# A change to a kernel

A Trainium2 kernel in raw Bass. Each change is traced through the code before it is run; then its result is given, and at the end why.

## The inputs

From the reference program:

~~~python
D_MODEL = 1024
BATCH = 1
SEQ = 256
DEPTH = 2
D_MIX = D_MODEL
SSD_INNER = D_MIX // 2
SSD_HEAD_DIM = 64
SSD_HEADS = SSD_INNER // SSD_HEAD_DIM
SSD_GROUPS = 2
SSD_STATE = 128
SSD_CONV = 4
SSD_CHUNK = 128
SSD_XBC = SSD_INNER + 2 * SSD_GROUPS * SSD_STATE
POOL_WIDTH = D_MIX // 4
POOL_GROUPS = 4
POOL_GROUP_DIM = POOL_WIDTH // POOL_GROUPS
ATTN_WIDTH = D_MIX - SSD_INNER - POOL_WIDTH
ATTN_HEAD_DIM = 64
ATTN_HEADS = ATTN_WIDTH // ATTN_HEAD_DIM
ROPE_DIM = ATTN_HEAD_DIM // 4
ROPE_THETA = 500000.0
MOBA_BLOCK = 256
MOBA_TOPK = 3
MOBA_QCHUNK = 64
D_FF = 2816
RMS_EPS = 1e-6
OFF_Z = 0
OFF_XBC = OFF_Z + SSD_INNER
OFF_DT = OFF_XBC + SSD_XBC
OFF_POOL = OFF_DT + SSD_HEADS
OFF_Q = OFF_POOL + POOL_WIDTH
OFF_K = OFF_Q + ATTN_WIDTH
OFF_V = OFF_K + ATTN_WIDTH
IN_COLS = OFF_V + ATTN_WIDTH
GRID_W = 64
CTX_LEN = 256
HEAD_DIM = 64
N_HEADS_A = 8
N_KV_A = 2
N_HEADS_B = 8
N_KV_B = 2
G_A = N_HEADS_A // N_KV_A
G_B = N_HEADS_B // N_KV_B
QA = N_HEADS_A * HEAD_DIM
def setup_inputs(seed=0):
    out = dict(first_inputs(seed))
    for name, value in second_inputs(seed + 1).items():
        if name != "x":
            out[name + "_2"] = value
    return out
def setup_inputs(seed=0):
    import zlib
    import numpy as np
    out = dict(_drawn_inputs(seed))
    spreads = {}
    factors = {'conv_b': 4.274,
     'ctx_2': 6.201,
     'ada_b_2': 4.182,
     'norm1_g_2': 3.318,
     'norm2_g_2': 3.616,
     'qnorm_a_2': 8.0,
     'knorm_a_2': 8.0,
     'qnorm_b_2': 8.0,
     'knorm_b_2': 8.0,
     'sink_b_2': 8.0}
    for name, (base, spread) in spreads.items():
        noise = np.random.default_rng([zlib.crc32(name.encode()), seed]).standard_normal(out[name].shape)
        drawn = base * np.exp(spread * noise) if base else spread * noise
        out[name] = jnp.asarray(drawn.astype(out[name].dtype))
    for name, factor in factors.items():
        out[name] = (out[name] * factor).astype(out[name].dtype)
    return out
~~~

## The kernel

This version passes the check below. Parts that the changes do not touch are left out, as marked.

~~~python
from contextlib import ExitStack, contextmanager
import numpy as np
import concourse.bass as bass
from concourse import mybir
F32 = mybir.dt.float32
F32R = mybir.dt.float32r
ACT = mybir.ActivationFunctionType
ALU = mybir.AluOpType
AX = mybir.AxisListType.X
P = 128
S = 256
NT = S // P
D = 1024
KD = D // P
DEPTH = 2
# ... lines 16 to 18 left out
FC = 256
FB = FC // P
N1 = F1 // FC
NX = FE // FC
NM = NE * NX
GC = 512
PIECE = 2048
# ... lines 26 to 28 left out
OFF_XBC, OFF_DT, OFF_U, OFF_Q, OFF_K, OFF_V = 512, 1536, 1544, 1800, 2056, 2312
# ... lines 30 to 42 left out
PER_TURN = {'act_ff1': {'a_done': 2,
             'a_free': 2,
# ... lines 45 to 50 left out
 'act_ff2': {'a_done': 2,
             'a_free': 2,
# ... lines 53 to 58 left out
 'act_ffn': {'a_done': 2,
             'a_free': 2,
# ... lines 61 to 66 left out
 'dve_ff1': {'ada_bias0': 16,
# ... lines 68 to 72 left out
             'hi': 6,
# ... lines 74 to 76 left out
 'dve_ff2': {'ada_bias0': 16,
# ... lines 78 to 82 left out
             'hi': 6,
# ... lines 84 to 86 left out
 'dve_ffn': {'hi': 6, 'ht_hi': 2, 'sg0': 2, 'sg1': 2},
# ... lines 88 to 109 left out
    def loop(self, engine, label, turns, start=0):
        before = dict(self.count)
# ... lines 112 to 115 left out
        per = {k: v - before.get(k, 0) for k, v in self.count.items() if v != before.get(k, 0)}
# ... lines 117 to 121 left out
    of = {"W": iter([(r, j) for r in range(NWIDE) for j in range(NX)]), "M": iter([(MID, j) for j in range(NX)]),
          "N": iter([(r, j) for r in range(TALL, LAST) for j in range(NX)]), "L": iter([(LAST, j) for j in range(NX)])}
    order = [next(of[kind]) for kind in kinds]
# ... lines 125 to 147 left out
def build(nc, T, out, mods, kept):
    ctx = ExitStack()
    with ctx:
# ... lines 151 to 158 left out
        sem = Sems()
        raw = sb("raw", [P, 3, PIECE])
        a_hi, a_lo = sb("a_hi", [P, 2, 2, PIECE], F32R), sb("a_lo", [P, 2, 2, PIECE], F32R)
# ... lines 162 to 169 left out
        sg = sb("sg", [P, NT, FC])
        hb = sb("hb", [P, NT, FC])
# ... lines 172 to 188 left out
        def over(name, at, shape, dt=F32):
# ... lines 190 to 232 left out
        crow = [raw[0:1, 2, c * GC:(c + 1) * GC] for c in range(2)]
# ... lines 234 to 289 left out
        before, count_to = rpart(0, P), rpart(P, P)
# ... lines 291 to 295 left out
        above, of_rank, times_id = rpart(432, NE, NE), rpart(496, NE, NE), rpart(560, NE, NE)
        by_expert, by_rank = rpart(624, 4, NE), rpart(656, 4, NE)
        sorted_by = rpart(688, 4, NE, NE)
        slot_gate = rpart(944, 8)
        twice = rpart(952, NT, 2, P // 2)
        onehot = [arena[:, ARENA - i * SLOTS - SLOTS:ARENA - i * SLOTS] for i in range(2)]
        assert e_at // 4 + 2 * SLOTS <= ARENA
        yc_hi, yc_lo = xg_hi[:, :, 0:P], xg_lo[:, :, 0:P]
        a2_hi, a2_lo, b2 = x_lo[:, :, 0:P], x_lo[:, :, P:2 * P], x_hi[:, :, 0:P]
        y2_hi, y2_lo = (x[:].rearrange("p k s -> p (k s)").rearrange("p (i n) -> p i n", n=D) for x in (x_hi, x_lo))
        onehot2 = [h[:].rearrange("p b s -> p (b s)")[:, 0:S] for h in (ht_hi, ht_lo)]
        BH = P // 2
        down_hi, down_lo = (d_hi, e_hi), (d_lo, e_lo)
        raws = [raw[:, 0, :], raw[:, 1, :], raw[:, 2, :], xn[:].rearrange("p t n -> p (t n)")]
        def tall(r):
            i = r - TALL
            return CAPS[i], slice(OFFS[i], OFFS[i] + CAPS[i])
        def summed(r):
            return P if r == LAST else CAPS[r - TALL]
        def banks_of(c):
            return 4 + c % 2, 5 - c % 2
        CONV_UNITS = [1024, 2048, 0, 1536, 2560, 512]
        def pair_of(p):
            return p // 8, p // 4 % 2, p % 4
        PAIRS = 16
        def heads_of(p):
            y, t, g = pair_of(p)
            return slice(t * 16 + y * 8 + 2 * g, t * 16 + y * 8 + 2 * g + 2)
        def values_of(u):
            return u // 4, u // 2 % 2, u % 2, (4 if u >= 14 else 6) + u % 2
        def out_of(n, half=None):
            y, t = n // 2, n % 2
            g0, ng = (0, 4) if half is None else (2 * half, 2)
            return slice(4 * y + g0, 4 * y + g0 + ng), slice(t * P, (t + 1) * P), slice(g0 * P, (g0 + ng) * P)
        XT = ((6, 7, 0, 1), (2, 3, 6, 7))
        def turned_x(t, k):
            return psum[:, XT[t][k // 2], (k % 2) * P:(k % 2) * P + P]
        block = ctx.enter_context(nc.Block())
        def colsof(row):
            return row.rearrange("(k p) -> p k", p=P)
        def kview(w):
            return w.rearrange("(k p) n -> p k n", p=P)
        IN_UNITS = [(OFF_DT, 8), (1024, 512), (512, 512), (OFF_U, 512), (OFF_K, 512), (0, 512)]
        @block.sync
        def _(sp):
            seen = Seen()
            def piece(j, src, dst, free=None):
                free = free or f"split{j}"
                sp.wait_ge(sem[free], seen(free))
                sp.sem_inc(sem["past_wait"], 1)
                sp.dma_start(dst, src).then_inc(sem[f"raw{j}"], 16)
            def plain(w, c0, n):
                v = kview(w)
                for j in range(2):
                    dst = raw[:, j, 0:4 * n].rearrange("p (k n) -> p k n", n=n)
                    piece(j, v[:, 4 * j:4 * j + 4, bass.ds(c0, n)], dst)
            def gate_up(wg, wu, c0, free=None):
                for j, w in enumerate((wg, wu)):
                    piece(j, kview(w)[:, :, bass.ds(c0, FC)],
                          raw[:, j, :].rearrange("p (k n) -> p k n", n=FC), free and f"{free}{j}")
            def down(wd, c0):
                piece(2, wd[bass.ds(c0, FC), :].rearrange("(b p) n -> p b n", p=P),
                      raw[:, 2, :].rearrange("p (b n) -> p b n", n=D))
            def ffn(label, wg, wu, wd, after, ada=None, loaded=False, halved=False, free=None):
                if halved:
                    for j in range(2):
                        sp.wait_ge(sem[f"split{j}"], seen(f"split{j}"))
                        for i, w in enumerate((wg, wu)):
                            sp.dma_start(raw[:, j, i * D:(i + 1) * D].rearrange("p (k n) -> p k n", n=FC),
# ... lines 365 to 370 stand in the diff
                            seen(f"split{j}")
                    gate_up(wg, wu, FC)
                if ada is None:
                    with seen.loop(sp, label, N1 - 2) as i:
                        gate_up(wg, wu, i * FC + 2 * FC)
                        down(wd, i * FC)
                else:
# ... lines 378 to 383 stand in the diff
                        for q in range(2):
                            sp.wait_ge(sem[f"ada_acc{q}"], seen(f"ada_acc{q}"))
# ... lines 386 to 396 stand in the diff
                after[1]()
            def layer(l):
                W = {k: T[k][l] for k in ("ff1_w_gate", "ff1_w_up", "ff1_w_down", "w_in", "w_out",
                                          "ff2_w_gate", "ff2_w_up", "ff2_w_down")}
                ffn("sp_ff1", W["ff1_w_gate"], W["ff1_w_up"], W["ff1_w_down"],
                    [lambda: plain(W["w_in"], *IN_UNITS[0]), lambda: plain(W["w_in"], *IN_UNITS[1])],
                    ada=(T["ada_w_2"][l], 0, 1), loaded=l > 0, halved=l == 0)
                for u in IN_UNITS[2:]:
                    plain(W["w_in"], *u)
                plain(W["w_out"], 0, GC)
                for c in range(2):
                    for j in range(2):
                        piece(j, kview(T["ada_w_2"][0])[:, 4 * j:4 * j + 4, bass.ds(l * D + c * GC, GC)],
                              raw[:, j, :].rearrange("p (k n) -> p k n", n=GC), f"ctx_used{j}" if c else None)
                seen("xt_psum", 4 * NT if l == 0 else 8 * NT + 7)
                sp.wait_ge(sem["xt_psum"], seen("xt_psum"))
                sp.sem_inc(sem["past_wait"], 1)
                for j in range(2):
                    sp.dma_start(wo_raw[:, j, :].rearrange("p (k n) -> p k n", n=GC),
                                 kview(W["w_out"])[:, 4 * j:4 * j + 4, GC:2 * GC]).then_inc(sem["last_in"], 16)
                if l + 1 < DEPTH:
                    first = [lambda: gate_up(T["ff1_w_gate"][l + 1], T["ff1_w_up"][l + 1], 0),
                             lambda: gate_up(T["ff1_w_gate"][l + 1], T["ff1_w_up"][l + 1], FC)]
                else:
                    first = [lambda: plain(T["attn_w_in_2"][0], 0, GC), lambda: plain(T["attn_w_in_2"][0], GC, GC)]
                ffn("sp_ff2", W["ff2_w_gate"], W["ff2_w_up"], W["ff2_w_down"], first, ada=(T["ada_w_2"][l], 1, 2), free="ctx_used")
            sp.dma_start(res[:], T["x"][0].rearrange("(t p) n -> p t n", p=P)).then_inc(sem["x_in"], 16)
            for l in range(DEPTH):
                layer(l)
            wi = T["attn_w_in_2"][0]
            plain(wi, 2 * GC, GC)
            plain(wi, 512, 256)
            plain(wi, 1280, 256)
            for c in range(2):
                plain(T["attn_w_out_2"][0], c * GC, GC)
            ffn("sp_ffn", T["ffn_w_gate_2"][0], T["ffn_w_up_2"][0], T["ffn_w_down_2"][0],
                [lambda: plain(T["conv_w_in_2"][0], CONV_UNITS[0], GC),
                 lambda: plain(T["conv_w_in_2"][0], CONV_UNITS[1], GC)])
            for c0 in CONV_UNITS[2:]:
                plain(T["conv_w_in_2"][0], c0, GC)
            for c in range(2):
                plain(T["conv_w_out_2"][0], c * GC, GC)
            plain(T["router_w_2"][0], 0, NE)
            mg, mu = T["moe_w_gate_2"][0], T["moe_w_up_2"][0]
            md = T["moe_w_down_2"][0]
            sp.wait_ge(sem["m_rows"], 1)
            for i, x in enumerate((x_hi, x_lo)):
                sp.dma_start(kept[i], f(x[:])).then_inc(sem["x_kept"], 16)
            sp.wait_ge(sem["m_ids"], 1)
            expert = {}
            for n, (what, c) in enumerate(PIECES):
                r, j = ORDER[c]
                if r not in expert:
                    expert[r] = sp.value_load(ids_int[0:1, r:r + 1], min_val=0, max_val=NE - 1)
                if n == FIRST:
                    sp.wait_ge(sem["m_xg"], KD + KD // 2)
                if BEFORE[n] is not None:
                    sp.wait_ge(sem["m_split"], BEFORE[n] + 1)
                to, arrived = raws[HOME[n]], sem[f"m_raw{HOME[n]}"]
                if n < 2:
                    for i, w in enumerate((mg, mu)):
                        sp.dma_start(to[:, i * D:(i + 1) * D].rearrange("p (k n) -> p k n", n=FC),
                                     kview(w[expert[r]])[:, 4 * n:4 * n + 4, 0:FC]).then_inc(arrived, 16)
                    continue
                if what < 2:
                    w = kview((mg, mu)[what][expert[r]])[:, :, j * FC:(j + 1) * FC]
                    sp.dma_start(to.rearrange("p (k n) -> p k n", n=FC), w).then_inc(arrived, 16)
                else:
                    w = md[expert[r]][j * FC:(j + 1) * FC, :].rearrange("(b p) n -> p b n", p=P)
                    sp.dma_start(to.rearrange("p (b n) -> p b n", n=D), w).then_inc(arrived, 16)
            for t in range(NT):
                for h in range(2):
                    cols = slice(h * 512, h * 512 + 512)
                    sp.wait_ge(sem["final"], 2 * t + h + 1)
                    sp.dma_start(out[0, t * P:(t + 1) * P, cols], res[:, t, cols]).then_inc(sem["stored"], 16)
            sp.wait_ge(sem["stored"], 64)
        @block.gpsimd
        def _(pool):
# ... lines 475 to 527 left out
            def pool_branch(l):
                W = T["pool_w"][l]
                pool.wait_ge(sem["uq_out"], seen("uq_out"))
                pool.sem_inc(sem["past_wait"], 1)
                n = PAD + S
                a, b = uw
                src, dst = a, b
                link(nc.gpsimd.tensor_copy(um[:], a[:, :, PAD:n]))
                for g in range(4):
                    w = 1 << g
                    lo = 2 * w - 1
                    link(nc.gpsimd.tensor_tensor(dst[:, :, lo:n], src[:, :, lo:n], src[:, :, lo - w:n - w], ALU.add))
                    rows = slice(64 * (g % 2), 64 * (g % 2) + 64)
                    c = g // 2
                    link(nc.gpsimd.tensor_tensor(pm[rows, c, :], dst[rows, c, PAD:n],
                                                 rcnt[rows, c, :], ALU.mult))
                    src, dst = dst, src
                nc.gpsimd.tensor_tensor(um[:], pm[:], um[:], ALU.subtract).then_inc(sem["pooled"], 1)
            def mixer_loads(l):
                for dst, src in [(convw, T["conv_w"][l].rearrange("j (c p) -> p j c", p=P)),
                                 (convb, T["conv_b"][l].rearrange("(c p) -> p c", p=P)),
                                 (dskip, bc(T["d_skip"][l])), (dtb, T["dt_bias"][l].unsqueeze(1)),
                                 (alog, T["a_log"][l].unsqueeze(1))] + [
                                 (poolw[64 * (g % 2):64 * (g % 2) + 64, g // 2, 64 * (g % 2):64 * (g % 2) + 64],
                                  T["pool_w"][l, g]) for g in range(4)]:
                    pool.dma_start(dst, src, allow_slow_non_contiguous=True).then_inc(sem["mix_par"], 16)
            for l in range(DEPTH):
                if l == 0:
                    gains_in()
                else:
                    columns([(0, colsof(T["ff1_norm_pre"][l]))])
                row(T["ff1_norm_post"][l])
                mixer_loads(l)
                modulation(l, "pool_ada1", 0)
                columns([(0, colsof(T["mix_norm_pre"][l]))])
                row(T["mix_norm_post"][l])
                for c in range(2):
                    pool.dma_start(crow[c], T["ada_b_2"][0][bass.ds(l * D + c * GC, GC)].unsqueeze(0)).then_inc(sem["ctx_bias"], 16)
                pool_branch(l)
                gains_in()
                pool.dma_start(gcol[:, 0, 0:4], colsof(T["ssd_norm"][l]), allow_slow_non_contiguous=True).then_inc(sem["gain"], 16)
                pool.dma_start(gcol[:, 0, 4:6], colsof(T["pool_scale"][l]), allow_slow_non_contiguous=True).then_inc(sem["gain"], 16)
                nc.gpsimd.memset(gcol[:, 0, 6:8], 1.0).then_inc(sem["gain_one"], 1)
                for c in range(2):
                    if c:
                        columns([(0, colsof(T["ff2_norm_pre"][l]))])
                    pool.wait_ge(sem["ctx_row"], seen("ctx_row", 2))
                    pool.sem_inc(sem["past_wait"], 1)
                    pool.dma_start(M[0, 0, bass.ds(l * D + c * GC, GC)].unsqueeze(0), crow[c]).then_inc(sem["ctx_stored"], 16)
                row(T["ff2_norm_post"][l])
                modulation(l, "pool_ada2", 1)
                pool.wait_ge(sem["ctx_stored"], seen("ctx_stored", 32))
            def part(l, r, i):
                return M[l, r, i * D:(i + 1) * D]
            G1, G2 = T["norm1_g_2"], T["norm2_g_2"]
            columns([(0, colsof(G1[0])), (1, colsof(part(0, 1, 0))), (2, colsof(part(0, 1, 1)))])
            row(part(0, 1, 2))
            load(ctxr, T["ctx_2"][0].rearrange("(t p) n -> p t n", p=P), "ctx_in")
            for dst, src in [(before, T["c_before"]), (count_to, T["c_count"]), (band[:], T["c_band"]),
                             (rope2, T["c_rope2"]), (nsink, bc(T["sink_b_2"][0])),
                             (convw2, T["conv_w_2"][0].rearrange("j (c p) -> p j c", p=P))] + [
                             (qkg[:, i, :], bc(T[n][0])) for i, n in enumerate(
                                 ("qnorm_a_2", "qnorm_b_2", "knorm_a_2", "knorm_b_2"))]:
                load(dst, src, "att_in")
            columns([(0, colsof(G1[0])), (1, colsof(part(0, 0, 0))), (2, colsof(part(0, 0, 1)))])
            pool.wait_ge(sem["att_in"], 16 * 10)
            for y in range(2):
                pool.wait_ge(sem["q_out"], y + 1)
                for t in range(NT):
# ... lines 597 to 602 stand in the diff
                row(part(l, 1, i + 2))
                if (l, i) == (1, 0):
                    seen("x_lo", KD)
            pool.wait_ge(sem["x_kept"], 32)
            pool.wait_ge(sem["m_spread_done"], 1)
            for i, x in enumerate((x_hi, x_lo)):
                pool.dma_start(f(x[:]), kept[i]).then_inc(sem["x_back"], 16)
            pool.wait_ge(sem["x_back"], 32)
        @block.tensor
        def _(pe):
            seen = Seen()
            seen.count.update({"raw0": 16, "raw1": 16, "split0": 1, "split1": 1, "split2": 1, "x_lo": 8, "ada_acc0": 1, "ada_acc1": 1})
            pe.sem_inc(sem["a_done"], 2)
            pe.sem_inc(sem["d_done"], 1)
            par = [0]
            def mm3(o, xh, xl, wh, wl, start, last):
                pe.matmul(o, xh, wh, start=start, stop=False, skip_group_check=True)
                pe.matmul(o, xh, wl, start=False, stop=False, skip_group_check=True)
                return pe.matmul(o, xl, wh, start=False, stop=last, skip_group_check=True)
            def keep_busy(bank, n):
                for _ in range(n):
                    pe.matmul(bank[:, 0:P], ident[:], ident[:], start=True, stop=True)
            def split_in():
                for j in range(2):
                    pe.wait_ge(sem[f"split{j}"], seen(f"split{j}"))
            def wview(n):
                b = par[0]
                return [w[:, b, :, 0:4 * n].rearrange("p j (k n) -> p j k n", n=n) for w in (a_hi, a_lo)]
            fresh = [0]
            def x_in(k):
                if fresh[0] and (fresh[0] == 1 or k % 2 == 0):
                    pe.wait_ge(sem["x_lo"], seen("x_lo", fresh[0]))
                if k == KD - 1:
                    fresh[0] = 0
            def turn_rows(t):
                for k in range(KD):
                    if k % (KD // 2) == 0:
                        pe.wait_ge(sem["res_ready"], seen("res_ready"))
                    ins = pe.transpose(turned_x(t, k), res[:, t, k * P:(k + 1) * P], ident[:])
                    if k % 2:
                        ins.then_inc(sem["xt_psum"], 1)
            def gate_up_by_tiles():
                split_in()
                b = par[0]
                for t in range(NT):
                    arrived = ("x_lo0", "x_lo")[t]
                    for k in range(KD):
                        pe.wait_ge(sem[arrived], seen(arrived))
                        wh, wl = (w[:, b, :, k * FC:(k + 1) * FC] for w in (a_hi, a_lo))
                        ins = mm3(psum[:, 4 + t, :].rearrange("p (a n) -> p a n", n=FC),
                                  x_hi[:, k, t * P:(t + 1) * P], x_lo[:, k, t * P:(t + 1) * P],
                                  wh, wl, k == 0, k == KD - 1)
                        if t == 0 and k == 5:
                            turn_rows(1)
                    ins.then_inc(sem["a_done"] if t else sem["gu0"], 1)
                par[0] ^= 1
            HELD = [[v.rearrange("p (k n) -> p k n", n=GC) for v in w] for w in ([h[:] for h in wo_hi], [wo_lo[:, j, :] for j in range(2)])]
            def plain_tok(outs, n, c0=0, w=None, last=True, rows=False, between=None, held=None):
                w = w or n
                wh, wl = held or [[v[:, j] for j in range(2)] for v in wview(n)]
                for t in range(NT):
                    for k in range(KD):
                        x_in(k)
                        if between and t and k == 5:
                            between(0)
                        ins = mm3(outs[t], x_hi[:, k, t * P:(t + 1) * P], x_lo[:, k, t * P:(t + 1) * P],
                                  wh[k // 4][:, k % 4, c0:c0 + w], wl[k // 4][:, k % 4, c0:c0 + w],
                                  k == 0, k == KD - 1)
                    if rows and t == 0:
                        ins.then_inc(sem["y0"], 1)
                if last:
                    ins.then_inc(sem["a_done"], 1)
                    par[0] ^= 0 if held else 1
            def plain_tr(outs, n, last=True):
# ... lines 677 to 685 left out
                if last:
                    ins.then_inc(sem["a_done"], 1)
# ... lines 688 to 690 left out
            def gate_up():
                split_in()
                b = par[0]
                for t in range(NT):
                    for k in range(KD):
                        x_in(k)
                        wh, wl = (w[:, b, :, k * FC:(k + 1) * FC] for w in (a_hi, a_lo))
                        ins = mm3(psum[:, 4 + t, :].rearrange("p (a n) -> p a n", n=FC),
                                  x_hi[:, k, t * P:(t + 1) * P], x_lo[:, k, t * P:(t + 1) * P],
                                  wh, wl, k == 0, k == KD - 1)
                    ins.then_inc(sem["a_done"] if t else sem["gu0"], 1)
# ... lines 702 to 712 left out
            def down(first):
                pe.wait_ge(sem["split2"], seen("split2"))
                pe.wait_ge(sem["ht"], seen("ht"))
                for t in range(NT):
                    ins = down_tile(t, d_hi, d_lo, ht_hi, ht_lo, first, False)
                ins.then_inc(sem["d_done"], 1)
# ... lines 719 to 739 left out
            def first_gate_up():
                for half in range(2):
                    pe.wait_ge(sem[f"split{half}"], seen(f"split{half}"))
                    for t in range(NT):
                        for k in range(4 * half, 4 * half + 4):
                            if t == 0:
                                x_in(k)
                            wh, wl = (w[:, 0, :, k * FC:(k + 1) * FC] for w in (a_hi, a_lo))
                            ins = mm3(psum[:, 4 + t, :].rearrange("p (a n) -> p a n", n=FC),
                                      x_hi[:, k, t * P:(t + 1) * P], x_lo[:, k, t * P:(t + 1) * P],
                                      wh, wl, k == 0, k == KD - 1)
                        if half:
                            ins.then_inc(sem["a_done"] if t else sem["gu0"], 1)
# ... lines 753 to 765 left out
            def ffn(label, n, ada=False, halved=False, by_tiles=False, next_by_tiles=False):
# ... lines 767 to 773 left out
                gate_up(); down(True)
# ... lines 775 to 777 left out
                with seen.loop(pe, label, (n - 3) // 2 - ada):
                    for q in range(2):
                        gate_up(); down(False)
# ... lines 781 to 783 left out
                if ada:
                    gate_up(); down(False); column_sum(1); turn_hidden()
                    gate_up(); down(False); turn_hidden()
                for _ in range((n - 3) % 2):
                    gate_up(); down(False); turn_hidden()
# ... lines 789 to 840 left out
            def moe_gate_up(c):
# ... lines 842 to 849 left out
                for t in range(2 if r < TALL else 1):
                    if t and c:
                        pe.wait_ge(sem["m_ht"], c)
                    for k in range(KD):
# ... lines 854 to 857 left out
                        wh, wl = (w[:, c % 2, :, k * FC:(k + 1) * FC] for w in (a_hi, a_lo))
                        o = psum[0:rows, banks_of(c)[t], :].rearrange("p (a n) -> p a n", n=FC)
# ... lines 860 to 971 left out
            def mixer():
# ... lines 973 to 986 left out
                def z_tile(t):
# ... lines 988 to 991 left out
                    if t:
                        ins.then_inc(sem["a_done"], 1)
                        par[0] ^= 1
                def context(c, bank):
                    if c == 0:
                        for j in range(2):
                            seen(f"raw{j}", 16 * (N1 + len(IN_UNITS) + 1))
                    for j in range(2):
                        pe.wait_ge(sem[f"raw{j}"], seen(f"raw{j}", 16))
                        for k in range(4):
                            ins = pe.matmul(bank[32 * k:32 * k + 32, :], cs[:, 4 * j + k, 0:1].broadcast_to([P, 32]),
                                            raw[:, j, k * GC:(k + 1) * GC], start=j == 0, stop=j == 1)
                        ins.then_inc(sem[f"ctx_used{j}"], 1)
                    if c:
                        for j in range(2):
                            seen(f"raw{j}", 16 * N1)
# ... lines 1008 to 1097 left out
            for l in range(DEPTH):
# ... lines 1099 to 1101 left out
                ffn("pe_ff1", N1, True, l == 0, l > 0)
                seen("res_ready", 2 * NT)
                to_x(16); mixer()
                ffn("pe_ff2", N1, True, by_tiles=True, next_by_tiles=l + 1 < DEPTH)
# ... lines 1106 to 1154 left out
            event("q_split2"); event("q_split2"); event("q_split2")
# ... lines 1156 to 1175 left out
            to_x(20); ffn("pe_ffn", N1)
# ... lines 1177 to 1192 left out
        def _(act):
            seen = Seen()
            seen.count.update({"a_done": 2, "y_done": 1, "raw0": 16, "raw1": 16})
# ... lines 1196 to 1203 left out
            def unit():
                act.wait_ge(sem["a_done"], seen("a_done"))
            def unit_skip():
                seen("a_done")
            def split_piece(j, n=PIECE, early=0):
                if j == 0:
                    act.wait_ge(sem["a_done"], seen("a_free") - early)
                act.wait_ge(sem[f"raw{j}"], seen(f"raw{j}", 16))
                go(a_hi[:, par[0], j, 0:n], raw[:, j, 0:n], ACT.Copy).then_inc(sem["hi"], 1)
                par[0] ^= j
            def split_a(n=PIECE):
                split_piece(0, n)
                split_piece(1, n)
            def split_half(j):
                if j == 0:
                    seen("a_free")
                act.wait_ge(sem[f"raw{j}"], seen(f"raw{j}", 16))
                go(a_hi[:, 0, :, j * D:(j + 1) * D], raw[:, j, :].rearrange("p (i n) -> p i n", n=D), ACT.Copy).then_inc(sem["hi"], 1)
                par[0] ^= j
            def split_d():
                act.wait_ge(sem["d_done"], seen("d_free"))
                act.wait_ge(sem["raw2"], seen("raw2", 16))
                go(d_hi[:], raw[:, 2, :], ACT.Copy).then_inc(sem["hi"], 1)
# ... lines 1227 to 1229 left out
            def silu(t, scaled):
                go(sg[:, t, :], psum[:, 4 + t, 0:FC], ACT.Silu, scale=xscale[:, t:t + 1] if scaled else 1.0).then_inc(sem[f"sg{t}"], 1)
            def period(u, ahead, last=False, scaled=False):
# ... lines 1233 to 1240 left out
                if last:
                    seen("d_free")
                    act.wait_ge(sem["last_in"], seen("last_in", 16))
                    go(w2_hi[:], xn[:].rearrange("p t n -> p (t n)"), ACT.Copy).then_inc(sem["hi"], 1)
                unit()
                silu(1, scaled)
            def ffn(label, n, nxt, split=False, scaled=False, by_tiles=False):
# ... lines 1248 to 1255 left out
                for t in range(NT):
# ... lines 1257 to 1259 left out
                    if t == 0 and not by_tiles:
                        split_piece(0)
# ... lines 1262 to 1281 left out
            def passage(wait, mean_of=None, piece=False):
                for t in range(NT):
# ... lines 1284 to 1288 left out
                    if t == 0:
                        if piece:
                            split_piece(1)
# ... lines 1292 to 1334 left out
            def passage_by_tiles(mean_of, wait, of_mixer):
# ... lines 1336 to 1345 left out
                split_piece(0, early=1 if of_mixer else 0)
# ... lines 1347 to 1355 left out
                split_piece(1)
# ... lines 1357 to 1365 left out
            def mixer():
# ... lines 1367 to 1396 left out
                for j in range(2):
                    seen(f"raw{j}", 32)
# ... lines 1399 to 1431 left out
                seen("a_free")
                act.wait_ge(sem["last_in"], seen("last_in", 32))
                for j in range(2):
                    go(wo_hi[j][:], wo_raw[:, j, :], ACT.Copy).then_inc(sem["hi"], 1)
            act.wait_ge(sem["pool_zero"], 8)
            table(ACT.Sqrt)
            for l in range(DEPTH):
# ... lines 1439 to 1446 left out
                ffn("act_ff1", N1, 4 * 8, l > 0, l > 0)
                passage(ffn_done(N1), D / 4, True)
                to_x(False); mixer()
                split_piece(0, early=1)
                split_piece(1)
                passage_by_tiles(D, unit, True)
                ffn("act_ff2", N1, PIECE, True, True, l + 1 < DEPTH)
                if l + 1 < DEPTH:
                    passage_by_tiles(D / 4, lambda: act.wait_ge(sem["d_done"], seen("y_done", N1)), False)
            passage(ffn_done(N1), D / 4, True)
            q5 = qq.rearrange("p t (y g v d) -> p t y v g d", y=2, v=2, d=64)
            def heads(ap):
                return ap.rearrange("p (g d) -> p g d", d=64)
            to_x()
            act.wait_ge(sem["ctx_in"], 16)
            pre_norm(lambda t: ctxr[:, t, :], lambda t: None)
            unit()
            for t in range(NT):
                for v in range(2):
                    ins = go(q5[:, t, 0, v], heads(psum[:, 4 + t, v * 256:(v + 1) * 256]), ACT.Copy)
            ins.then_inc(sem["heads_out"], 1)
            act.wait_ge(sem["heads_out"], 1)
            qsq3 = qsq.rearrange("p (t n) -> p t n", t=NT)
            go(qsq3[:, :, 0:512], qq[:, :, 0:512], ACT.Square).then_inc(sem["q_out"], 1)
            split_a()
            unit()
            go(kk[:, 2:4, 0:P], psum[:, 6:8, 0:P], ACT.Copy)
            go(vk[:, 2:4, 0:P], psum[:, 6:8, P:2 * P], ACT.Copy)
            for t in range(NT):
                ins = go(q5[:, t, 1, 0], heads(psum[:, 6 + t, 256:512]), ACT.Copy)
            ins.then_inc(sem["heads_out"], 1)
            split_a(4 * 256)
            unit()
            to_x()
            split_a(4 * 256)
            for t in range(NT):
                go(q5[:, t, 1, 1], heads(psum[:, 4 + t, 0:256]), ACT.Copy)
            go(vk[:, 2:4, P:2 * P], psum[:, 4:6, 384:512], ACT.Copy)
            link(go(kk[:, 2:4, P:2 * P], psum[:, 4:6, 256:384], ACT.Copy))
            go(qsq3[:, :, 512:1024], qq[:, :, 512:1024], ACT.Square).then_inc(sem["q_out"], 1)
            go(ksq[:, 512:1024], kk[:, 2:4, :].rearrange("p t n -> p (t n)"), ACT.Square).then_inc(sem["squares"], 1)
            event("sum_ready")
            go(rms, rms, ACT.Sqrt, scale=1.0 / 64, bias=epsc[:, 0:1]).then_inc(sem["head_root"], 1)
            for y, b in ((0, 6), (1, 0)):
                unit()
                ins = go(kk[:, 0:2, y * P:(y + 1) * P], psum[:, b:b + 2, 0:P], ACT.Copy)
                go(vk[:, 0:2, y * P:(y + 1) * P], psum[:, b:b + 2, P:2 * P], ACT.Copy).then_inc(sem["heads_out"], 1)
            link(ins)
            go(ksq[:, 0:512], kk[:, 0:2, :].rearrange("p t n -> p (t n)"), ACT.Square).then_inc(sem["squares"], 1)
            event("sum_ready")
            go(ctx_rms, ctx_rms, ACT.Sqrt, scale=1.0 / 64, bias=epsc[:, 0:1]).then_inc(sem["head_root"], 1)
            table(ACT.Exp)
            event("qk2_psum")
            blocks = psum[:, 0:4, :].rearrange("p b (h s) -> p (b h) s", s=S)
            go(x_hi[:, 0:4, :], blocks[:, 0:4], ACT.Copy).then_inc(sem["qk_hi2"], 1)
            go(x_hi[:, 4:8, :], blocks[:, 4:8], ACT.Copy).then_inc(sem["qk_hi2"], 1)
            event("qk2_psum")
            go(k_hi, psum[:, 4:6, :], ACT.Copy).then_inc(sem["qk_hi2"], 1)
            def exps(p):
                act.wait_ge(sem["amax"], 4 * DEPTH + p + 1)
                h = heads_of(p)
                for v in range(2):
                    n = 2 * p + v
                    go(prob2[p % 2][:, v, :], psum[:, 2 * (p % 2) + v, :], ACT.Exp, scale=rms[:, h][:, v:v + 1], bias=sm2[:, 1, n:n + 1],
                       accum_out=sm2[:, 2, n:n + 1]).then_inc(sem["probs2"], 1)
                if pair_of(p)[0]:
                    go(sm2[:, 0, 2 * p:2 * p + 2], sm2[:, 0, 2 * p:2 * p + 2], ACT.Exp).then_inc(sem["sink_exp"], 1)
            def turned_probs(p):
                y, t, g = pair_of(p)
                n = p // 4
                for v in range(2):
                    act.wait_ge(sem["pT2_psum"], 2 * p + v + 1)
                    if n > 1 and g == 0:
                        act.wait_ge(sem["pv2_psum"], 2 * (n - 2) + 2)
                    go(pT2[n % 2][v][:, :, g * P:(g + 1) * P], psum[:, 4 + v, :].rearrange("p (j q) -> p j q", q=P), ACT.Copy
                       ).then_inc(sem["pT2"], 1)
            def values_out(n, half=None):
                k, q, at = out_of(n, half)
                act.wait_ge(sem["pv2_psum"], 2 * n + (1 if half == 0 else 2))
                go(out_t[64:P, k, q], psum[64:P, 5 if half else 7, at].rearrange("p (g q) -> p g q", q=P), ACT.Copy).then_inc(sem["out_v1"], 1)
            def out_hi(k, done):
# ... lines 1528 to 1539 stand in the diff
                if p in (11, 13):
                    out_hi(p - 11, 2)
            table(ACT.Sqrt)
            for half in range(2):
                values_out(3, half)
                out_hi(4 + 2 * half, 4 + half)
            unit()
            split_a()
            unit()
            passage(None); to_x(); table(ACT.Silu); ffn("act_ffn", N1, PIECE)
            passage(None, None, True); to_x()
            for half in range(2):
                if half:
                    split_a()
                unit()
                go(cg, psum[:, 4 + 2 * half:6 + 2 * half, :].rearrange("p b (h s) -> p (b h) s", s=S), ACT.Copy).then_inc(sem["cg"], 1)
                split_a(); unit()
                split_a(); unit()
                if half == 0:
                    event("cg_used")
            event("mixed_conv")
            for k in range(KD):
                go(x_hi[:, k, :], mod[:, k, :], ACT.Copy).then_inc(sem["x_hi"], 1)
            split_a()
            unit()
            split_a(4 * NE)
            unit()
            passage(None); to_x()
            unit()
            event("top2")
            go(lg[:, 6, :, 0:1], lg[:, 6, :, 0:1], ACT.Exp).then_inc(sem["top2_exp"], 1)
            table(ACT.Silu)
            def hi(n):
                what, c = PIECES[n]
                act.wait_ge(sem[f"m_raw{HOME[n]}"], RAW_AT[n])
                if what < 2:
                    if c > 1:
                        act.wait_ge(sem["m_half"], HALVES[c - 1])
                    to = a_hi[:, c % 2, what, :]
                else:
                    if c > 1:
                        act.wait_ge(sem["m_down"], c - 1)
                    if c == 1:
                        act.wait_ge(sem["m_xg_lo"], KD + KD // 2)
                    to = down_hi[c % 2][:]
                of = raws[HOME[n]]
                if n < 2:
                    to, of = a_hi[:, 0, :, n * D:(n + 1) * D], of.rearrange("p (i n) -> p i n", n=D)
                go(to, of, ACT.Copy).then_inc(sem["m_hi"], 1)
            def gathered2(pair):
                act.wait_ge(sem["m_xg"], pair + 1)
                for k in (2 * pair, 2 * pair + 1):
                    of = psum[:, k // 2, (k % 2) * S:(k % 2) * S + P + BH]
                    go(a2_hi[:, k, :], of[:, 0:P], ACT.Identity, bias=gcol[:, 1, k:k + 1], scale=gcol[:, 3, k:k + 1])
                    ins = go(b2[:, k, 0:BH], of[:, P:P + BH], ACT.Identity, bias=gcol[:, 1, k:k + 1], scale=gcol[:, 3, k:k + 1])
                ins.then_inc(sem["m_xg_hi"], 1)
            def gathered(k):
                act.wait_ge(sem["m_xg"], KD // 2 + k + 1)
                bank = k % 3
                go(xg_hi[:, k, :], psum[:, bank, 0:PLAIN], ACT.Identity, bias=gcol[:, 1, k:k + 1],
                   scale=gcol[:, 3, k:k + 1])
                go(x_both[:, k, 0:P // 2], psum[:, bank, PLAIN:SLOTS], ACT.Identity, bias=gcol[:, 1, k:k + 1],
                   scale=gcol[:, 3, k:k + 1]).then_inc(sem["m_xg_hi"], 1)
            act.wait_ge(sem["x_kept"], 32)
            gathered2(0)
            gathered2(1)
            hi(0)
            gathered2(2)
            hi(1)
# ... lines 1609 to 1621 left out
            def moe_silu(c, t):
# ... lines 1623 to 1632 left out
                go(sg[0:rows, t, :], psum[0:rows, banks_of(c)[t], 0:FC], ACT.Silu).then_inc(sem["m_sg"], 1)
# ... lines 1634 to 1656 left out
            for c in range(NM):
# ... lines 1658 to 1662 left out
                if c + 1 < NM:
                    hi(n)
                if two:
                    moe_silu(c, 0)
                if c + 1 < NM:
                    hi(n + 1)
# ... lines 1669 to 1672 left out
                hi(n)
# ... lines 1674 to 1676 left out
        def _(dve):
            seen = Seen()
            seen.count.update({"a_done": 2, "y_done": 1})
# ... lines 1680 to 1695 left out
            def unit():
                dve.wait_ge(sem["a_done"], seen("a_done"))
            def unit_skip(n=1):
                seen("a_done", n)
            def split_piece(j, n=PIECE):
                event("hi")
                V.tensor_tensor(a_lo[:, par[0], j, 0:n], raw[:, j, 0:n], f(a_hi[:, par[0], j, 0:n]),
                                ALU.subtract).then_inc(sem[f"split{j}"], 1)
                par[0] ^= j
            def split_a(n=PIECE):
                split_piece(0, n)
                split_piece(1, n)
            def split_half(j):
                event("hi")
                h, o = (w[:, 0, :, j * D:(j + 1) * D] for w in (a_hi, a_lo))
                V.tensor_tensor(o, raw[:, j, :].rearrange("p (i n) -> p i n", n=D), f(h), ALU.subtract).then_inc(sem[f"split{j}"], 1)
                par[0] ^= j
            def split_d():
                event("hi")
                V.tensor_tensor(d_lo[:], raw[:, 2, :], f(d_hi[:]), ALU.subtract).then_inc(sem["split2"], 1)
# ... lines 1716 to 1719 left out
            def hidden(t, scale):
                event(f"sg{t}")
                up = psum[:, 4 + t, FC:2 * FC]
# ... lines 1723 to 1726 left out
            def period(u, ahead, scale=None, ada=None, last=False):
# ... lines 1728 to 1734 left out
                if last:
                    event("hi")
# ... lines 1737 to 1753 left out
            def ffn(label, n, nxt, scale=None, ada=False, split=False, by_tiles=False):
# ... lines 1755 to 1762 left out
                for t in range(NT):
# ... lines 1764 to 1767 left out
                    if t == 0 and not by_tiles:
                        split_piece(0)
# ... lines 1770 to 1816 left out
            def passage(wait, eps=None, piece=False, n_gain=1):
                event("gain_row", 16)
                column_scale(n_gain)
                for t in range(NT):
# ... lines 1821 to 1840 left out
                    if t == 0 and piece:
                        split_piece(1)
# ... lines 1843 to 1863 left out
            def passage_by_tiles(eps, wait, of_mixer):
# ... lines 1865 to 1879 left out
                split_piece(0)
# ... lines 1881 to 1893 left out
                split_piece(1)
# ... lines 1895 to 1898 left out
            def mixer():
# ... lines 1900 to 2018 left out
                for j in range(2):
                    event("hi")
# ... lines 2021 to 2027 left out
            for l in range(DEPTH):
# ... lines 2029 to 2036 left out
                ffn("dve_ff1", N1, 4 * 8, by_row if l else None, ada=True, split=l > 0)
                passage(ffn_done(N1), 4 * EPS, True)
# ... lines 2039 to 2041 left out
                ffn("dve_ff2", N1, PIECE, by_row, ada=True, split=True, by_tiles=l + 1 < DEPTH)
                if l + 1 < DEPTH:
                    passage_by_tiles(4 * EPS, lambda: dve.wait_ge(sem["d_done"], seen("y_done", N1)), False)
            passage(ffn_done(N1), 4 * EPS, True, 3)
# ... lines 2046 to 2103 left out
            for y in range(2):
                event("qk_hi2")
                V.tensor_tensor(x_lo[:, 4 * y:4 * y + 4, :], blocks[:, 4 * y:4 * y + 4], f(x_hi[:, 4 * y:4 * y + 4, :]),
                                ALU.subtract).then_inc(sem["q_split2"], 1)
            event("qk_hi2")
            V.tensor_tensor(k_lo, psum[:, 4:6, :], f(k_hi), ALU.subtract).then_inc(sem["q_split2"], 1)
            def maxima(p):
                y, t, g = pair_of(p)
                c = slice(2 * p, 2 * p + 2)
                dve.wait_ge(sem["scores"], 4 * DEPTH + p + 1)
# ... lines 2114 to 2140 left out
            for p in range(PAIRS):
# ... lines 2142 to 2144 left out
                if p in (2, 4, 7, 9):
                    split_piece(int(p in (4, 9)))
# ... lines 2147 to 2156 left out
            to_x(3); ffn("dve_ffn", N1, PIECE)
            passage(ffn_done(N1), None, True, 3)
# ... lines 2159 to 2230 left out
            def piece_lo(n):
                what, c = PIECES[n]
                dve.wait_ge(sem["m_hi"], n + 1)
                h, o = (a_hi[:, c % 2, what, :], a_lo[:, c % 2, what, :]) if what < 2 else (down_hi[c % 2][:], down_lo[c % 2][:])
                of = raws[HOME[n]]
                if n < 2:
                    h, o = (w[:, 0, :, n * D:(n + 1) * D] for w in (a_hi, a_lo))
# ... lines 2238 to 2300 left out
            def moe_hidden(c, t):
# ... lines 2302 to 2318 left out
                V.scalar_tensor_tensor(hb[0:rows, t, :], sg[0:rows, t, :], g, psum[0:rows, banks_of(c)[t], FC:2 * FC],
# ... lines 2320 to 2404 left out
def kernel(**inputs):
# ... lines 2406 to 2418 left out
    mods = nc.dram_tensor("mods", (DEPTH, 2, ADA), F32).ap()
# ... lines 2420 to 2423 left out
~~~

## The check

Each version is built for the chip and then run in the instruction-level simulator with its race detector on. The run must end, and the outputs must be finite and agree with the reference within bounds. A version can fail by a data race, a semaphore race, a deadlock, NaN or inf, wrong values, a read of memory that it has not written, or a refusal by the build. The simulator fills memory that was never written with NaN and refuses most reads of bytes that still belong to an earlier tile. The race detector takes semaphore waits and drains, with what follows from them, as order. Queue order serves between TensorE's matmuls and transposes, except in the row-tile case below; on another engine it does not order a compute instruction's write after an earlier compute instruction's read, whatever the distance. It also counts as data races, when nothing orders them, two engines on one PSUM bank and 32-partition quadrant, reads included; two matmuls from different row tiles of one tiling mode into one bank and quadrant; and two Pool instructions in which different Q7 cores both read or both write the same 16 partitions, the cores being counted from each operand's start partition. A wait on an engine's compute instruction covers its earlier compute instructions. Most reads of SBUF or PSUM bytes last written under another tensor's name are refused, padding included.

## Change 1, to the kernel above

~~~diff
--- before.py
+++ after.py
@@ -365,6 +365,8 @@
                                          kview(w)[:, 4 * j:4 * j + 4, 0:FC]).then_inc(sem[f"raw{j}"], 16)
                     gate_up(wg, wu, FC)
                 elif not loaded:
+                    if free:
+                        sp.wait_ge(sem["last_in"], seen("last_in", 32))
                     gate_up(wg, wu, 0, free)
                     if free:
                         for j in range(2):
@@ -378,6 +380,7 @@
                     gate_up(wg, wu, 2 * FC)
                     if ada[1]:
                         sp.wait_ge(sem["ctx_stored"], seen("ctx_stored", 32))
+                    down(wd, 0)
                     sp.wait_ge(sem["res_ready"], seen("res_ready", ada[2] * 2 * NT))
                     sp.sem_inc(sem["past_wait"], 1)
                     with seen.loop(sp, label, 4) as i:
@@ -386,11 +389,11 @@
                             sp.sem_inc(sem["past_wait"], 1)
                             sp.dma_start(adaw[:, q], kview(ada[0])[:, :, bass.ds(i * 2 * AC + (ada[1] * 8 + q) * AC, AC)]
                                          ).then_inc(sem[f"ada_in{q}"], 16)
-                            down(wd, i * 2 * FC + q * FC)
                             gate_up(wg, wu, i * 2 * FC + (3 + q) * FC)
-                    down(wd, (N1 - 3) * FC)
+                            down(wd, i * 2 * FC + (1 + q) * FC)
                 sp.dma_start(xn[:].rearrange("p t n -> p (t n)").rearrange("p (b n) -> p b n", n=D),
                              wd[(N1 - 1) * FC:N1 * FC, :].rearrange("(b p) n -> p b n", p=P)).then_inc(sem["last_in"], 16)
+                seen("last_in", 16)
                 after[0]()
                 down(wd, (N1 - 2) * FC)
                 seen("split2")
@@ -597,6 +600,13 @@
                     q = qq[:, t, y * 512:(y + 1) * 512].rearrange("p (h d) -> p h d", d=64)
                     ins = nc.gpsimd.tensor_tensor(q, q, qkg[:, y:y + 1, :].broadcast_to([P, 8, 64]), ALU.mult)
                 ins.then_inc(sem["q_gained"], 1)
+            UNITS = DEPTH * (2 * N1 + len(IN_UNITS) + 2) + 5
+            pool.wait_ge(sem["q_split2"], 3)
+            for n in range(2):
+                pool.wait_ge(sem["a_done"], UNITS + n + 1)
+                for j in range(2):
+                    pool.wait_ge(sem[f"raw{j}"], 16 * (UNITS + DEPTH + 2 + n))
+                    nc.gpsimd.tensor_copy(a_hi[:, 1 - n, j, :], raw[:, j, :]).then_inc(sem["hi"], 1)
             gains_in()
             for l, i, g in ((0, 3, G2), (1, 0, G1), (1, 3, G2)):
                 columns([(0, colsof(g[l])), (1, colsof(part(l, 1, i))), (2, colsof(part(l, 1, i + 1)))])
@@ -1528,12 +1538,13 @@
                 act.wait_ge(sem["out_v1"], done)
                 act.wait_ge(sem["out_v0"], done)
                 go(x_hi[:, k:k + 2, :], out_t[:, k:k + 2, :], ACT.Copy).then_inc(sem["x_hi"], 2)
+            for j in range(2):
+                seen(f"raw{j}", 32)
+            seen("a_free"); seen("a_free")
             exps(0)
             for p in range(PAIRS):
                 if p + 1 < PAIRS:
                     exps(p + 1)
-                if p in (1, 3, 6, 8):
-                    split_piece(int(p in (3, 8)))
                 turned_probs(p)
                 if p > 4 and p % 4 == 1:
                     values_out(p // 4 - 1)
~~~

### Trace

**Step 1, the hunks.**
1. `sync`, `ffn`: with `free` set (the two ff2 calls), a wait on `last_in` now precedes the first `gate_up`.
2. `down(wd, 0)`, into `raw[:, 2]`, moves before the `res_ready` wait.
3. In the four-trip loop, `gate_up` comes before `down`, and `down` is one chunk later. The trailing `down(wd, (N1 - 3) * FC)` goes. `seen("last_in", 16)` books the existing `xn` load.
4. `gpsimd`: four `tensor_copy` from `raw[:, j]` to `a_hi[:, 1 - n, j]`, with waits on `q_split2`, `a_done` and `raw{j}`, and increments of `hi`.
5. `act`: four `split_piece` calls leave the attention loop; `raw0`, `raw1` and `a_free` are advanced in its books.

**Step 2, last_in.** Layer 0: the ff1 load of `xn` books 16, and the two `wo_raw` loads bring 48. The new wait asks 16 + 32 = 48. The ff2 `xn` load books 64. Layer 1 gives 80, then a wait for 112 = 64 + 16 + 32, then 128. Every increment needed was issued earlier on the same queue, and those DMAs wait on nothing once issued. The final `ffn` has `free=None` and skips the wait. No cycle and no off-by-one.

**Step 3, down and gate_up indices.** With N1 = 2816 / 256 = 11, chunks 0 and 1 and `gate_up(2)` precede the loop. First trip: `gate_up` 3, `down` 1, `gate_up` 4, `down` 2. A middle trip, i = 2: gate 7, down 5, gate 8, down 6. Last trip, i = 3: gate 9, down 7, gate 10, down 8. Then come `xn` (chunk 10), `after[0]`, and `down` 9. The old order of these transfers was gate 2, down 0, gate 3, down 1, ..., gate 10, down 8, which is the same sequence. Only the `adaw` loads moved, each from before `down(m)` to after it. Per-trip totals of `split0`, `split1`, `split2` and `ada_acc` stay the same, so the loop's booked increments agree.

**Step 4, raw[:, 2] in ff2.** Could `down(wd, 0)` overwrite `crow`, which is `raw[0:1, 2, ...]`? The context row leaves by `pool.dma_start(M[0, 0, ...], crow[c]).then_inc(sem["ctx_stored"], 16)`, twice per layer. The line just above the moved call is `sp.wait_ge(sem["ctx_stored"], seen("ctx_stored", 32))`, so both stores have finished reading. Earlier weight reads end with `split2`, which `piece` waits for. In ff1 the previous layer's `crow` was covered by its own ff2 wait. `res_ready` still stands before the first `adaw` write, so that buffer keeps its guard.

**Step 5, can the later adaw load deadlock?** `adaw` load m now also needs `split2` for chunk m-1. It would hang only if DVE or PE consumed load m before splitting down chunk m-1. DVE's `period` body is left out. On PE, `gate_up(); down(True)` stands before the repeated part, which covers loads with a lag (`column_sum(1)` in the tail at `gate_up` 8), so consumption of load m falls near period m+1 or later. The split of chunk m-1 is about one period old by then. No printed line shows a cycle. The `ada_acc` wait no longer delays `down(m)`, which only loosens that side.

**Step 6, the pool's a_done constants.** UNITS = 2 × (22 + 6 + 2) + 5 = 65. Units per layer are 11 + 6 + 2 + 11 = 30, the second w_out being the held one, and the attention inputs are five. `a_done` starts at 2. The old act split for unit 66 waited for `a_done` ≥ 66, which is unit 64 finished; the next waited for 67. Pool waits for 66 and 67, the same. Parity: the held unit does not toggle, so 29 × 2 + 5 = 63 toggles leave `par` = 1. Unit 66 uses buffer 1 and unit 67 buffer 0, matching `1 - n`. DVE still toggles twice and act drops two toggles, so both end at 1.

**Step 7, the raw constants.** Transfers on `raw{j}` before unit 66: 65 units, minus 2 held (those use `last_in`), plus 4 context pieces, plus 1 because the halved first unit posts twice, makes 68. Unit 66 completes at 69 × 16 and unit 67 at 70 × 16. The code asks UNITS + DEPTH + 2 + n = 69 + n. PE's own count confirms the scheme: 16 + 16 × 18 + 16 = 320 = 20 × 16 for the first context piece. Act books 32 on each `raw{j}` and two on `a_free`, as the four removed pieces did.

**Step 8, hi now has two producers.** Could an act increment stand in for a pool one? Before: act's last `hi` is for unit 65. DVE consumes it before its third `q_split2`, and pool waits for `q_split2` ≥ 3. The other `qk_hi2` copies do not touch `hi`. After: act's next `hi` is the `split_a()` following the p loop. To get there act passes `exps(15)`, which waits for `amax` of pair 15. DVE reaches that only after its split at p = 9, the fourth pool `hi`. So the four are bracketed on both sides, and they increment one after another on one engine.

**Step 9, data order of the pool copies.** Write of `a_hi[:, 1]`: its readers were PE's unit 64, covered by `a_done` ≥ 66, and DVE's subtract, which PE had waited for through `split`. `a_hi[:, 0]` is covered the same way by 67. Read of `raw`: covered by the full transfer count. Refill of `raw[:, j]` waits for `split{j}`, which DVE raises after `event("hi")`, which pool raises at completion. PE reads `a_hi` only after `split`, so it inherits pool's write. All four copies start at partition 0 over 128 partitions, so each core stays on its own rows. Both operands are in SBUF. The Trainium skill's GPSIMD reference lists `tensor_copy` among its memory operations and bars only PSUM. fp32 to F32R is a dtype change on write; DVE subtracts whatever was written, so hi + lo still restores the value. The skill does not say how Pool rounds F32R.

**Step 10, does pool now block someone?** Pool's n = 1 needs unit 67 in `raw`, hence DVE's splits of unit 66 at p = 2 and 4, hence pairs 0 to 4 through PE, act and DVE. The printed act side of these pairs waits on `amax`, `pT2_psum`, `pv2_psum`; pool produces none of them. Pool's delayed work is gains and rows, of which the first gains are needed by `passage(None)` after the output projection.

**Step 11, order formerly given by act's hi.** DVE at p = 2, 4, 7, 9 used to learn of act's earlier reads through `hi`. Act exps and `turned_probs` carry their own increments (`probs2`, `pT2`, `sink_exp`), and pairs 10 to 15 had no split to lean on. DVE's lines 2114 to 2156 are left out, so this stays a small residual risk. For act, `amax` waits replace what the removed `raw` waits brought.

**Step 12, weighing.** No count is off and no printed access is unordered. The riskiest new access is pool's write to `a_hi[:, 1 - n]`, closed by `pool.wait_ge(sem["a_done"], UNITS + n + 1)` with the matching parity; the shared `hi` is closed by `q_split2` before and `amax` after. The forecast is a pass, with a lost implicit order in DVE's unseen attention lines as the leading doubt.

Verdict before the run: it passes the check (chance of passing: 78 in 100).

### Result

The version passed the check. It also gave the right result on a Trainium2 chip.

## Why change 1 passed

A near version failed with a data race:

~~~text
RaceCondition: Single-core race (core 0)
WRITE(raw) without proper synchronization with prior op READ(raw) that updates ctx_stored to 32, but this WRITE only waited on ctx_stored >= 16. Both are SDMA packets (numbered per (queue, engine) ring, over the whole run, in the order their producers registered them): prior is packets on SWDGE queue 0 (qPoolDynamic) engines 0,1,2,3,4,5,6,7,8,9,10,11,12,13,14,15 (#42 on engine 0); current is packets on HWDGE queue of SP (qSPDynamicHW) engines 0,1,2,3,4,5,6,7,8,9,10,11,12,13,14,15 (#70 on engine 0): different DMA queues, and nothing but a waited semaphore orders packets across queues. Remedy: w [cut]
[cut]
~~~

From that version to this one:

~~~diff
--- before.py
+++ after.py
@@ -379,7 +379,7 @@
                 else:
                     gate_up(wg, wu, 2 * FC)
-                    down(wd, 0)
                     if ada[1]:
                         sp.wait_ge(sem["ctx_stored"], seen("ctx_stored", 32))
+                    down(wd, 0)
                     sp.wait_ge(sem["res_ready"], seen("res_ready", ada[2] * 2 * NT))
                     sp.sem_inc(sem["past_wait"], 1)
~~~

The change moves `down(wd, 0)`, which fills all of `raw[:, 2]`, ahead of the `res_ready` wait. In ff2 the same bytes hold `crow`, that is `raw[0:1, 2, c * GC:(c + 1) * GC]`, and the pool queue stores both rows with `pool.dma_start(M[0, 0, ...], crow[c]).then_inc(sem["ctx_stored"], 16)`. The `split2` wait inside `piece` concerns an earlier down piece and says nothing about those stores. What keeps the write safe is `sp.wait_ge(sem["ctx_stored"], seen("ctx_stored", 32))`, which stands directly before `down(wd, 0)`.

The near version has the two lines the other way round. Its message names a WRITE of `raw` on the SP queue against a READ that brings `ctx_stored` to 32, with only 16 waited for. That value belongs to the second store of layer 0, likely the one of `crow[1]`. How 16 was already covered is not shown by a printed line. The rule is in the message, which puts it as nothing but a waited semaphore ordering packets across queues, and the skill's DMA page gives the completion semaphore as the ordering a kernel author has; in this kernel it is the wait on `ctx_stored` that orders SP's load after the pool queue's stores.

The new pool copies hold by their counts: `a_done` 66 and 67, raw transfers 69 and 70, and buffers 1 and 0. The shared `hi` is bracketed by `q_split2` before and `amax` after.

The trace in hindsight. The forecast was right. Step 4 decided it: it named `crow` inside `raw[:, 2]` and the `ctx_stored` wait just above the moved call, the protection whose loss the near version shows. Recounted, steps 2, 6 and 7 stand: `last_in` 48 and 112, UNITS 65, 68 earlier transfers on each `raw{j}`, and 63 toggles. 

Step 5 guessed the consumption lag of the `adaw` loads, since `period` is left out. Steps 8, 10 and 11 rest partly on DVE's left-out attention lines. The pass settles these doubts for the simulator, and the correct chip result shows that this program ran there without a hang. Step 9's open point, Pool's rounding to F32R, did no visible harm in either run.

To carry over. When a load into a shared staging buffer is issued earlier, list every DMA on another queue that still reads any slice of that buffer. Check that the load stays behind a wait for the full completion count of all such reads, because a wait for the buffer's usual consumer does not by itself cover them: it does so only if what that consumer had waited for includes them.
